# A change to a kernel

A Trainium2 kernel in Tile. Each change is traced through the code before it is run; then its result is given, and at the end why.

## The inputs

From the reference program:

~~~python
D_MODEL = 1024
BATCH = 1
SEQ = 1024
DEPTH = 1
EPS = 1e-6
A_HEAD_DIM = 64
A_HEADS_PER_GROUP = 4
A_GROUPS = ((128, 1), (512, 4), (2048, 16))
A_HEADS = A_HEADS_PER_GROUP * len(A_GROUPS)
A_WIDTH = A_HEADS * A_HEAD_DIM
A_OUT = A_HEADS_PER_GROUP * A_HEAD_DIM
A_ROT_DIM = A_HEAD_DIM // 4
A_ROPE_THETA = 500000.0
B_HEADS = 8
B_NOPE = 64
B_ROPE = 32
B_QK = B_NOPE + B_ROPE
B_V = 64
B_Q_RANK = 512
B_KV_RANK = 256
B_ROPE_THETA = 10000.0
B_BLOCK = 128
B_OUT = B_HEADS * B_V
D_FF = 4 * D_MODEL
IN_A = 3 * A_WIDTH
IN_B = B_Q_RANK + B_KV_RANK + B_ROPE
IN_G = 2 * D_MODEL
IN_TOTAL = IN_A + IN_B + IN_G
kernel_name = "hybrid_dilated_swa_mla_block"
_drawn_inputs = setup_inputs
def setup_inputs(seed: int = 0) -> dict:
    key = jax.random.key(seed)
    ks = jax.random.split(key, 18)
    f = jnp.float32
    def w(k, shape):
        return jax.random.normal(k, shape, f) * (shape[0] ** -0.5)
    def gain(k, n):
        return 1.0 + 0.05 * jax.random.normal(k, (n,), f)
    return {
        "x": jax.random.normal(ks[0], (BATCH, SEQ, D_MODEL), f),
        "norm_mix_pre": gain(ks[1], D_MODEL),
        "w_in": w(ks[2], (D_MODEL, IN_TOTAL)),
        "b_gate": 0.02 * jax.random.normal(ks[3], (IN_G,), f),
        "mla_q_norm": gain(ks[4], B_Q_RANK),
        "mla_w_uq": w(ks[5], (B_Q_RANK, B_HEADS * B_QK)),
        "mla_kv_norm": gain(ks[6], B_KV_RANK),
        "mla_w_ukv": w(ks[7], (B_KV_RANK, B_HEADS * (B_NOPE + B_V))),
        "w_o_a": w(ks[8], (A_OUT, D_MODEL)),
        "w_o_b": w(ks[9], (B_OUT, D_MODEL)),
        "w_out": w(ks[10], (D_MODEL, D_MODEL)),
        "norm_mix_post": gain(ks[11], D_MODEL),
        "norm_mlp_pre": gain(ks[12], D_MODEL),
        "w_ff1": w(ks[13], (D_MODEL, D_FF)),
        "w_ff2": w(ks[14], (D_FF, D_MODEL)),
        "norm_mlp_post": gain(ks[15], D_MODEL),
    }
def setup_inputs(seed=0):
    import zlib
    import numpy as np
    out = dict(_drawn_inputs(seed))
    spreads = {}
    factors = {'b_gate': 8.0}
    for name, (base, spread) in spreads.items():
        noise = np.random.default_rng([zlib.crc32(name.encode()), seed]).standard_normal(out[name].shape)
        drawn = base * np.exp(spread * noise) if base else spread * noise
        out[name] = __import__('jax').numpy.asarray(drawn.astype(out[name].dtype))
    for name, factor in factors.items():
        out[name] = (out[name] * factor).astype(out[name].dtype)
    return out
~~~

## The kernel

This version passes the check below. Parts that the changes do not touch are left out, as marked.

~~~python
from contextlib import ExitStack
import numpy as np
import concourse.bass as bass
import concourse.tile as tile
from concourse import mybir
from concourse.masks import make_identity
from concourse._compat import with_exitstack
F32 = mybir.dt.float32
F32R = mybir.dt.float32r
AF = mybir.ActivationFunctionType
ALU = mybir.AluOpType
AX = mybir.AxisListType
P = 128
S = 1024
D = 1024
KT = D // P
TT = S // P
EPS = 1e-6
BIG = 3.0e38
NEG = -1.0e30
HA = 64
NJ = 4
NQK = 384
QR, KVR, ROPE = 512, 256, 32
BH, BQK, BV = 8, 96, 64
A_SCALE = HA ** -0.5
B_SCALE = BQK ** -0.5
DFF = 4096
def f32(ap):
    return ap.bitcast(F32)
class Filler:
    def __init__(self, gen):
        self.gen, self.credit = gen, 0.0
    def run(self, ns):
        self.credit += ns
        while self.credit > 0 and self.gen is not None:
            try:
                self.credit -= next(self.gen)
            except StopIteration:
                self.gen = None
    def upto(self, there):
        while self.gen is not None and not there():
            try:
                next(self.gen)
            except StopIteration:
                self.gen = None
        self.credit = 0.0
@with_exitstack
def tile_hybrid_block(ctx: ExitStack, tc: tile.TileContext, a: dict):
    nc = tc.nc
    V, C, G, PE, SP = nc.vector, nc.scalar, nc.gpsimd, nc.tensor, nc.sync
    def pool(stack, name, side="left", **kw):
        return stack.enter_context(tc.tile_pool(name=name, bufs=1, side=side, reuse_waits="tile", **kw))
    def psum_pool(stack, name):
        return stack.enter_context(tc.tile_pool(name=name, bufs=1, space=bass.MemoryType.PSUM, reuse_waits="tile"))
    ctx.enter_context(tc.manual_schedule())
    const = pool(ctx, "const")
    dram = ctx.enter_context(tc.tile_pool(name="dram", bufs=1, space=bass.MemoryType.DRAM))
    zg = [dram.tile([P, S], F32, name=f"zg{i}") for i in range(2 * KT)]
    hd = [dram.tile([P, D], F32, name=f"hd{i}") for i in range(TT)]
    ud = [dram.tile([P, S], F32, name=f"ud{i}") for i in range(DFF // P)]
    st_ps = ExitStack()
    ps = [psum_pool(st_ps, "psP")]
    def wide(name, tag="w", bufs=1):
        return ps[0].tile([P, 1024], F32, tag=tag, name=name, bufs=bufs)
    nbank = {}
    def bank(name, tag="n", bufs=None):
        return ps[0].tile([P, 512], F32, tag=tag, name=name, bufs=bufs or nbank[tag])
    def split(hi, lo, src, sub=None):
        C.copy(hi, src)
        (sub or V).tensor_sub(lo, src, f32(hi))
    def mm3(out, lhs, rhs, first, last):
        (lh, ll), (rh, rl) = lhs, rhs
        PE.matmul(out, lh, rh, start=first, stop=False)
        PE.matmul(out, lh, rl, start=False, stop=False)
        PE.matmul(out, ll, rh, start=False, stop=last)
    class Seven:
        def __init__(self, fetch, b, first, rest, parts, tmp, work, nz=4):
            self.load, self.b, self.first, self.rest, self.parts = fetch, b, first, rest, parts
            self.tmp, self.work, self.nz = tmp, work, nz
            self.raw, self.ops, self.s1 = {}, {}, {}
        def fetch(self, u, *es):
            for e in es:
                self.raw[u, e] = self.load(u, e)
        def blocks(self, u):
            return [self.raw[u, e][:, c:c + 512] for e in range(2) for c in (0, 512)]
        def take(self, u, name, src):
            self.ops[name, u] = self.parts(src)
        def first_parts(self, u):
            self.take(u, "a11", self.raw[u, 0][:, :512])
            self.take(u, "a12", self.raw[u, 0][:, 512:])
        def times(self, out, u, name, b, first, last):
            wh, wl = self.ops.pop((name, u))
            for k in range(4):
                c = slice(k * P, (k + 1) * P)
                bh, bl = self.b[b](k)
                PE.matmul(out, wh[:, c], bh, start=first and k == 0, stop=False, skip_group_check=True)
                PE.matmul(out, wh[:, c], bl, start=False, stop=False, skip_group_check=True)
                PE.matmul(out, wl[:, c], bh, start=False, stop=k == 3, skip_group_check=True)
        def p1(self, u):
            z = bank("ps_z1", "n", self.nz)
            self.times(z, u, "a11", "b11", True, True)
            self.s1[u] = [z]
        def keep1(self, u):
            self.s1[u].append(self.work())
            C.copy(self.s1[u][1], self.s1[u][0])
        def p2(self, u):
            self.times(self.s1[u][0], u, "a12", "b21", False, True)
        def sums(self, u, new=None):
            a11, _, a21, a22 = self.blocks(u)
            new = new or self.tmp
            s1, s2 = new(), new()
            V.tensor_add(s1, a21, a22)
            V.tensor_sub(s2, s1, a11)
            return s1, s2
        def sum_parts(self, u, s1, s2):
            self.take(u, "s2", s2)
            self.take(u, "s1", s1)
        def all_parts(self, u, x):
            if x:
                self.take(u, "a11", self.raw[u, 0][:, :512])
            s1, s2 = self.sums(u)
            yield
            self.sum_parts(u, s1, s2)
            yield
            if x:
                self.take(u, "a12", self.raw[u, 0][:, 512:])
            yield from self.late_parts(u, s2)
        def late_parts(self, u, s2):
            a11, a12, a21, a22 = self.blocks(u)
            s3, s4 = self.tmp(), self.tmp()
            V.tensor_sub(s3, a11, a21)
            V.tensor_sub(s4, a12, s2)
            yield
            self.take(u, "s3", s3)
            self.take(u, "s4", s4)
            yield
            self.take(u, "a22", a22)
            yield
# ... lines 140 to 168 left out
    HD = KT // 2
    gpre = const.tile([P, KT], F32, name="gpre")
    SP.dma_start(gpre, a["g_pre"])
    ident = const.tile([P, P], F32, name="ident")
    make_identity(nc, ident)
    mhalf = const.tile([P, TT], F32, name="mhalf")
    G.memset(mhalf, -0.5)
    ones = const.tile([P, 1], F32, name="ones")
    G.memset(ones, 1.0)
    bgate = const.tile([P, 2 * KT], F32, name="bgate")
    glat = const.tile([P, 6], F32, name="glat")
    r = const.tile([P, TT], F32, name="r")
    rkv = const.tile([P, TT], F32, name="rkv")
    rq = const.tile([P, TT], F32, name="rq")
    r1 = const.tile([P, TT], F32, name="r1")
    r2 = const.tile([P, TT], F32, name="r2")
    kpe = const.tile([P, TT, ROPE], F32, name="kpe")
    def rsqrt(out, v):
        G.tensor_tensor(out, v, mhalf[:, :v.shape[1]], op=ALU.pow)
    vd = dram.tile([S, 6 * 192], F32, name="vd")
    rx = [dram.tile([192, S], F32, name=f"rx{i}") for i in range(2)]
    nx = dram.tile([1152, S], F32, name="nx")
    lat = [dram.tile([P, S], F32, name=f"lat{i}") for i in range(6)]
    st_oA, st_oB = ExitStack(), ExitStack()
    oA_pool = pool(st_oA, "oA", "right")
    oA = oA_pool.tile([P, 2, S], F32, name="oA")
    oA4 = [oA[:, i, c:c + 512] for i in range(2) for c in (0, 512)]
    st_x = ExitStack()
    X = {}
    def open_x(*names):
        for n in names:
            px_ = pool(st_x, f"x_{n}", "right")
            X[n] = [px_.tile([P, HD, 512], F32R, name=f"x_{n}{c}") for c in "hl"]
    open_x("b21", "b22", "t1", "b11")
    QUARTER = {(0, 0): "b11", (0, 1): "t1", (1, 0): "b21", (1, 1): "b22"}
# ... lines 204 to 206 left out
    pwk = pool(st_p, "pwk")
    pop = pool(st_p, "pop")
    st_0 = ExitStack()
    p0 = pool(st_0, "p0", "right")
    xrow = [p0.tile([P, D], F32, name=f"xrow{t}") for t in range(TT)]
    rbc = p0.tile([P, 2, 512], F32, name="rbc")
    vos = oA.rearrange("p k t -> p (k t)")
    G.memset(vos[:, :1728], 1.0)
    def fetch_p(src):
        raw = praw.tile([P, 1024], F32, tag="raw", name="raw_p", bufs=4)[:, :src.shape[-1]]
        SP.dma_start(raw, src)
        return raw
    def op_p(src, sub=G):
        n = src.shape[-1]
        hi, lo = [pop.tile([P, 512], F32R, tag="op", name="op_p", bufs=17)[:, :n] for _ in range(2)]
        split(hi, lo, src, sub)
        return hi, lo
    def work_p():
        return oA4.pop() if last_unit else pwk.tile([P, 512], F32, tag="wk", name="wk", bufs=16)
    def tmp_p():
        return ptS.tile([P, 512], F32, tag="tS", name="tS_p", bufs=8)
    halves = [slice(0, 512), slice(512, S)]
    NV = (384, 416)
    xraw, wv = [], {}
    last_unit = []
    def fetch_v(i, m):
        n = 2 * NV[i]
        wv[i, m] = fetch_p(a[f"w_v{i + 1}"][:, m * n:(m + 1) * n])
    def parts_v(i, m):
        n = NV[i]
        raw = wv.pop((i, m))
        return [op_p(raw[:, c:c + n]) for c in (0, n)]
    row = lambda t: SP.dma_start(xrow[t], a["x"][t * P:(t + 1) * P, :])
    for k in range(KT):
        xraw.append([work_p() for _ in halves])
# ... lines 242 to 252 left out
    ss = const.tile([P, TT], F32, name="ss")
    def square(t):
        if t % 2:
            C.activation(xrow[t], xrow[t], AF.Square, accum_out=ss[:, t:t + 1])
        else:
            V.tensor_tensor_reduce(out=xrow[t], in0=xrow[t], in1=xrow[t], scale=1.0, scalar=0.0,
                                   op0=ALU.mult, op1=ALU.add, accum_out=ss[:, t:t + 1])
    w1, w2 = [], []
    for k in range(KT):
        i, kk = divmod(k, HD)
        for j in range(2):
            hi, lo = X[QUARTER[i, j]]
            C.activation(hi[:, kk], xraw[k][j], AF.Copy, scale=gpre[:, k:k + 1])
            V.scalar_tensor_tensor(lo[:, kk], xraw[k][j], gpre[:, k:k + 1], f32(hi[:, kk]),
                                   op0=ALU.mult, op1=ALU.subtract)
            if k % 2 == 0 and j == 0:
                w1 += parts_v(0, k // 2)
        if k > 1:
# ... lines 271 to 275 left out
    def project(tiles, out, w, n):
        for k in range(KT):
            for t in tiles:
                hi, lo = X[QUARTER[k // HD, t // HD]]
                c = slice(t % HD * P, t % HD * P + P)
                mm3(out[t][:, :n], (hi[:, k % HD, c], lo[:, k % HD, c]), w[k], k == 0, k == KT - 1)
    def store_v(t, pp, i, scale):
        vo = vos[:, t % 3 * 576:t % 3 * 576 + 576]
        v4 = vo.rearrange("p (c u d) -> p c u d", c=3, u=3)
        C.activation(v4[:, :, 0:3:2, :], pp[:, :384].rearrange("p (c e d) -> p c e d", c=3, e=2), AF.Copy, scale=scale)
        SP.dma_start(vd[t * P:(t + 1) * P, i * 576:i * 576 + 576], vo)
# ... lines 287 to 314 left out
    def store_2(t, scale):
        store_v(t, out2[t], 1, scale)
        C.activation(kpe[:, t, :], out2[t][:, 384:416], AF.Copy, scale=scale)
    NU = 17
# ... lines 319 to 353 left out
    def put(u, e, j, z):
        tok = halves[j]
        if u < 2:
            done[e, j] = z
            if (1 - e, j) in done:
                z1, z2 = done.pop((0, j)), done.pop((1, j))
                o = [tmp_p() for _ in range(4)]
                cos, sin = tabs[0][j], tabs[1][j]
# ... lines 362 to 372 left out
        if u < 6:
            n = (2 * (u - 2) + e) * P
            SP.dma_start(nx[n:n + P, tok], z)
        elif u < 9:
            i = min(u - 6, 1)
            if u < 8 and e == j:
                C.activation(sums[i][j], z, AF.Square)
            else:
# ... lines 381 to 391 left out
    def put_first(u, z):
        o = work_p()
        C.copy(o, z)
        put(u, 0, 0, o)
    proj.work, proj.first, proj.rest = work_p, put_first, put
    def mean_square(i, rank, out):
        pp = bank("ps_st", "n", 2)
        for t in range(TT):
            PE.matmul(pp[:, t:t + 1], sums[i][t // 4][:, t % 4 * P:t % 4 * P + P], ones, start=True, stop=True)
        V.tensor_scalar(out, pp[:, :TT], 1.0 / rank, EPS, op0=ALU.mult, op1=ALU.add)
        rsqrt(out, out)
# ... lines 403 to 441 left out
    def fetch(src, rp=pw, bufs=4):
        raw = rp.tile([P, 1024], F32, tag="raw", name="raw", bufs=bufs)
        m = src.shape[-1]
        SP.dma_start(raw[:, :m], src)
        return raw[:, :m]
    def parts(raw, tag="W", size=768, bufs=8, sub=G):
        m = raw.shape[-1]
        hi = pw.tile([P, size], F32R, tag=tag, name=f"{tag}h", bufs=bufs)
        lo = pw.tile([P, size], F32R, tag=tag, name=f"{tag}l", bufs=bufs)
        split(hi[:, :m], lo[:, :m], raw, sub)
        return hi, lo
    def parts_g(raw, sub=G):
        return parts(raw, "wg", 1024, 4, sub)
    def tokens(ap, g, b):
        if g == 0:
            return ap[:, b * P:(b + 1) * P]
        d = 4 if g == 1 else 8
        v = ap.rearrange("p (i d) -> p d i", d=d)
        if g == 1:
            return v[:, b // 2, (b % 2) * P:(b % 2 + 1) * P]
        return v[:, b, :]
    QT, KTt, vt = {}, {}, {}
    def load_qk(j, g):
        for s_, (d, tag) in enumerate(((QT, "Q"), (KTt, "K"))):
            t_ = pqk.tile([HA + 1, S], F32, tag=tag, name=tag, bufs=5)
            d[j, g] = t_
            u = 6 * j + 3 * s_ + g
            for i in range(2):
                SP.dma_start(t_[8 * i:8 * i + 8], rx[i][8 * u:8 * u + 8])
            SP.dma_start(t_[16:HA], nx[48 * u:48 * u + 48])
        chores.append(lambda: G.memset(KTt[j, g][HA:HA + 1], -1.0))
    def load_v(g, pr):
        t_ = pa.tile([P, TT, 192], F32, tag="v", name="v", bufs=3)
        vt[g, pr] = t_
        c = (2 * g + pr) * 192
        src = vd[:, c:c + 192]
        if g == 0:
            SP.dma_start(t_, src.rearrange("(b p) c -> p b c", p=P))
        elif g == 1:
            src = src.rearrange("(h p d) c -> p d h c", h=2, d=4)
            for d in range(4):
                SP.dma_start(t_[:, 2 * d:2 * d + 2], src[:, d])
        else:
            SP.dma_start(t_, src.rearrange("(p b) c -> p b c", b=TT))
    chores = []
    load_qk(0, 0)
    q_raw = {}
    Qtok = pb.tile([P, TT, BH * BQK], F32, name="Qtok")
    def fetch_q(i):
        o = (3072, 4096, 3072, 4608)[i]
        q_raw[i] = Qtok.rearrange("p t c -> p (t c)")[:, o:o + 1024].rearrange("p (k t) -> p k t", k=4)
        for k in range(4):
            SP.dma_start(q_raw[i][:, k], lat[2 + k][:, i * 256:(i + 1) * 256])
    def parts_q(i):
        qp = [pw.tile([P, 1024], F32R, tag="wg", name="qp", bufs=4).rearrange("p (k t) -> p k t", k=4) for _ in range(2)]
        split(*qp, q_raw.pop(i), G if i else V)
        return qp
    w_uq = [fetch(a["w_uq"][:, k * 768:k * 768 + 768]) for k in range(4)]
    fetch_q(0)
    madd, m01, padd, p01 = [pmask.tile([P, n], F32, name=f"mask{i}") for i, n in enumerate((256, 512, P, P))]
    cb = p1.tile([P, TT, 32], F32, name="cb")
    sb = p1.tile([P, TT, 32], F32, name="sb")
# ... lines 504 to 506 left out
    SP.dma_start(cb, a["cos_b"])
    SP.dma_start(sb, a["sin_b"])
    load_qk(0, 2)
    for t_, n in ((padd, "par_add"), (m01, "band_01"), (p01, "par_01")):
        SP.dma_start(t_, a[n])
    wuq = [parts(x, sub=V if i == 3 else G) for i, x in enumerate(w_uq)]
    while chores:
        chores.pop(0)()
    chores += [lambda: load_v(0, 0), lambda: load_v(1, 0), lambda: load_v(2, 0), lambda: load_qk(1, 0), lambda: load_qk(1, 1)]
    chores += [lambda x=x: SP.dma_start(*x) for x in leave]
    def band(b, n):
        return (64 if b == 0 else 0), (192 if b == n - 1 else 256)
    def other(ap, g, b):
        n = TT if g == 0 else 2
        bb = b if g == 0 else b % 2
        lo, hi = band(bb, n)
        t0 = bb * P - 64 + lo
        if g == 0:
            return ap[:, t0:t0 + hi - lo]
        return ap.rearrange("p (i d) -> p d i", d=4)[:, b // 2, t0:t0 + hi - lo]
    def rounded(j, g):
        qh = pr_.tile([HA, S], F32R, tag="qh", name="qh", bufs=2)
        kh = pr_.tile([HA, S], F32R, tag="kh", name="kh", bufs=2)
        (V.tensor_copy if j or g else C.copy)(qh, QT[j, g][0:HA])
        C.copy(kh, KTt[j, g][0:HA])
        return qh, kh
    mgs = {}
    def maxima(j, g, b0, qh, kh):
# ... lines 535 to 546 left out
        for b, dst, mask, m in todo:
            junk = pa.tile([P, 256], F32, tag="junk", name="junk", bufs=1)
            V.tensor_tensor_reduce(out=junk[:, :m], in0=dst, in1=mask, scale=1.0, scalar=-BIG,
                                   op0=ALU.add, op1=ALU.max, accum_out=mgs[j][:, g, b:b + 1])
    def shift_a(j, g):
        row = QT[j, 0][HA:HA + 1]
        for hf in range(2):
            pm = bank("ps_mT")
            for b in range(4):
                PE.transpose(pm[0:HA + 1, b * P:(b + 1) * P],
                             mgs[j][:, g, hf * 4 + b:hf * 4 + b + 1].to_broadcast([P, HA + 1]), ident)
            src = pm[HA:HA + 1, :]
            if g == 0:
                C.copy(row[:, hf * 512:hf * 512 + 512], src)
            else:
                d = 4 if g == 1 else 8
                mine = row.rearrange("p (i d) -> p i d", d=d)[:, :, hf * d // 2:(hf + 1) * d // 2]
                V.tensor_max(mine, src.rearrange("p (d i) -> p i d", d=d // 2), mine)
    def shifts(j):
        mgs[j] = pa.tile([P, 3, TT], F32, tag="mg", name="mg", bufs=2)
        for g in range(3):
            for n, b in enumerate(range(0, TT, 2 if g < 2 else 4)):
                if n == 0:
                    now = near.pop()
                maxima(j, g, b, *now)
                if b + 4 == TT and g < 2:
                    near.append(rounded(j, g + 1))
                if g and n == 1:
                    shift_a(j, g - 1)
                yield 420 if j else 800
        yield 800
        shift_a(j, 2)
        if j + 1 < NJ:
            near.append(rounded(j + 1, 0))
        yield 2500
        C.copy(QT[j, 1][HA:HA + 1], QT[j, 0][HA:HA + 1])
        V.tensor_copy(QT[j, 2][HA:HA + 1], QT[j, 0][HA:HA + 1])
    def attend_a(j):
        pr, e = divmod(j, 2)
        po = wide("ps_oA")
        seen = set()
        def pv(g, b, rhs, out, bk):
            PE.matmul(out, vt[g, pr][:, b, e * 64:e * 64 + P], rhs, start=bk not in seen, stop=False, skip_group_check=True)
            seen.add(bk)
        def scores(g, b0):
            pq = bank("ps_sA")
            pt = pa.tile([P, 512], F32, tag="pA", name="pA", bufs=4)
            q, k = QT[j, g], KTt[j, g]
            if g < 2:
                n = TT if g == 0 else 2
# ... lines 597 to 638 left out
        for g, b0 in [(g, b) for g in range(2) for b in range(0, TT, 2)] + [(2, 0), (2, 4)]:
            late.append((g, b0, scores(g, b0)))
            yield 420
            if len(late) > 2:
                values(*late.pop(0))
        for l in late:
            yield 420
            values(*l)
        mine, its = (slice(0, 64), slice(64, 128)) if e == 0 else (slice(64, 128), slice(0, 64))
        C.copy(oA[mine, pr], po[mine])
        if e == 0:
            Lp[0] = pw.tile([P, 1024], F32, tag="raw", name="Lp", bufs=4)
        V.tensor_copy(Lp[0][mine], po[its])
        if e == 1:
            L = Lp[0]
            def norm(c):
                n = slice(c, c + P)
                V.reciprocal(L[:, n], L[:, n])
                G.tensor_mul(oA[:, pr, n], oA[:, pr, n], L[:, n])
            chores.extend(lambda c=c: norm(c) for c in range(0, S, P))
    Lp = [None]
    kvh = pkv.tile([P, 2, S], F32R, name="kvh")
    kvl = pkv.tile([P, 2, S], F32R, name="kvl")
    def rope_b(v, c, s, n):
        t1 = p1.tile([P, n, 32], F32, tag="rb", name="rb1", bufs=2)
        t2 = p1.tile([P, n, 32], F32, tag="rc", name="rb2", bufs=1)
        G.tensor_mul(t1, v, c)
        G.tensor_mul(t2[:, :, 0:16], v[:, :, 16:32], s[:, :, 0:16])
        G.tensor_mul(t2[:, :, 16:32], v[:, :, 0:16], s[:, :, 16:32])
        G.tensor_add(v, t1, t2)
    NB = 5
    ready = []
    def query_steps():
# ... lines 672 to 688 left out
        for t in range(TT):
            i = t // 2
            if t % 2 == 0 and i + 1 < 4:
                qps.append(parts_q(i + 1))
            if t % 2 == 0 and i + 2 < 4:
                fetch_q(i + 2)
            if t == 5:
                wu.append(fetch(a["w_uk"]))
            if t == 6:
                wu.append(fetch(a["w_uv"]))
                wu[0] = parts_g(wu[0])
            for c in range(2 if t < 6 else 1):
                yield from four(t, c)
# ... lines 702 to 710 left out
        queries_b(0, 0)
        yield 430
        yield from four(7, 1)
        queries_b(0, 1)
        yield 430
        ready.append(True)
        yield 0
        wu[1] = parts_g(wu[1], V)
        yield 1300
        for b in range(NB):
            values_b(0, b, "n")
            yield 420
    ups = Filler(query_steps())
    def latents_kv():
        raws = [fetch(lat[i]) for i in range(2)]
        def times_r(j):
            pr = bank("ps_r")
            for t in range(4):
                PE.transpose(pr[:, t * P:(t + 1) * P], rkv[:, 4 * j + t:4 * j + t + 1].to_broadcast([P, P]), ident)
            for i in range(2):
                V.tensor_mul(raws[i][:, halves[j]], raws[i][:, halves[j]], pr)
        chores.extend(lambda j=j: times_r(j) for j in range(2))
        chores.extend(lambda i=i: split(kvh[:, i], kvl[:, i], raws[i], G) for i in range(2))
    NR = BQK + 1
    stK = ExitStack()
    KTh, KTl, QTh, QTl, mxp = [], [], [], [], []
    toks = halves
    wu = []
    pk_ = pool(stK, "pk")
    def open_b():
        mxp.append(pk_)
        for n, d, q in (("KTh", KTh, 2), ("KTl", KTl, 2), ("QTh", QTh, 1), ("QTl", QTl, 1)):
            d += [pk_.tile([NR, S], F32R, name=f"{n}{i}") for i in range(q)]
        for i in range(2):
            G.memset(f32(KTh[i][96:97]), -1.0)
            G.memset(f32(KTl[i][96:97]), 0.0)
        G.memset(f32(QTl[0][96:97]), 0.0)
    def third_b():
        pk_ = pool(stK, "pk3")
        for n, d in (("QTh", QTh), ("QTl", QTl)):
            d.append(pk_.tile([NR, S], F32R, name=f"{n}1"))
        G.memset(f32(QTl[1][96:97]), 0.0)
        for n, d, x in (("KTh", KTh, -1.0), ("KTl", KTl, 0.0)):
            d.append(pk_.tile([NR, S], F32R, name=f"{n}2"))
            G.memset(f32(d[2][96:97]), x)
    vB, vpool = {}, []
    def keys_b(pr, hf, tag="d"):
        tok = slice(hf * 512, hf * 512 + 512)
        pp = bank("ps_kB", tag)
        for k in range(2):
            o = slice(k * 512 + pr * P, k * 512 + pr * P + P)
            mm3(pp, (wu[0][0][:, o], wu[0][1][:, o]), (kvh[:, k, tok], kvl[:, k, tok]), k == 0, k == 1)
        def take(e):
            i = (2 * pr + e) % 3
            split(KTh[i][0:64, tok], KTl[i][0:64, tok], pp[e * 64:e * 64 + 64])
        return take
    def queries_b(h, hf):
        e = h % 2
        tok = slice(hf * 512, hf * 512 + 512)
        pq = bank("ps_qB", "d")
        for t in range(4):
            PE.transpose(pq[0:BQK, t * P:(t + 1) * P], Qtok[:, hf * 4 + t, h * BQK:(h + 1) * BQK], ident)
        split(QTh[e][0:BQK, tok], QTl[e][0:BQK, tok], pq[0:BQK])
    mx = {}
    def max_b(h, t):
        if t == 0:
            mx[h] = mxp[0].tile([P, 2, TT], F32, tag="mx", name="mx", bufs=2)
        for hf in range(2):
            pq = bank("ps_mB", "d")
            PE.matmul(pq, QTh[h % 2][0:BQK, t * P:(t + 1) * P],
                      KTh[h % 3][0:BQK, hf * 512:hf * 512 + 512], start=True, stop=True)
            V.reduce_max(mx[h][:, hf, t:t + 1], pq, axis=AX.X)
        if t == TT - 1:
            V.tensor_max(mx[h][:, 0], mx[h][:, 0], mx[h][:, 1])
    def shift_b(h, hf):
        pq = bank("ps_mBT", "d")
        for t in range(4):
            PE.transpose(pq[0:NR, t * P:(t + 1) * P], mx[h][:, 0, hf * 4 + t:hf * 4 + t + 1].to_broadcast([P, NR]), ident)
        C.copy(QTh[h % 2][96:97, hf * 512:hf * 512 + 512], pq[96:97])
    def kpe_b(hf):
        pq = bank("ps_kpe", "d")
        for t in range(4):
            PE.transpose(pq[0:ROPE, t * P:t * P + P], kpe[:, 4 * hf + t, :], ident)
        split(KTh[0][64:96, toks[hf]], KTl[0][64:96, toks[hf]], pq[0:ROPE])
        for x in (KTh, KTl):
            G.tensor_copy(x[1][64:96, toks[hf]], x[0][64:96, toks[hf]])
    def first_b():
        yield 0
        for t in range(TT):
            max_b(0, t)
            yield 0
        yield 0
        for hf in range(2):
            shift_b(0, hf)
        yield 0
    def values_b(bt, b, tag="d"):
        pp = bank("ps_vB", tag)
        for k in range(2):
            o = slice(k * 512 + bt * 256, k * 512 + bt * 256 + 256)
            tok = slice(b * P, (b + 1) * P)
            mm3(pp[:, :256], (kvh[:, k, tok], kvl[:, k, tok]), (wu[1][0][:, o], wu[1][1][:, o]), k == 0, k == 1)
        for u in range(2):
            i, bufs = (0, 2 * NB) if (b < NB if bt == 0 else u == 1 and 0 < b <= NB) else (1, 24 - 2 * NB)
            vtile = vpool[i].tile([P, 2, 192], F32R, tag="vB", name=f"vB_{bt}_{b}_{u}", bufs=bufs)
            vB[2 * bt + u, b] = vtile
            G.memset(f32(vtile[:, 0, 64:128]), 1.0)
            G.memset(f32(vtile[:, 1, 64:128]), 0.0)
            dst = vtile.rearrange("p s (c d) -> p s c d", d=64)[:, :, 0:3:2, :]
            src = pp[:, u * 128:u * 128 + 128].rearrange("p (e d) -> p e d", e=2)
            split(dst[:, 0], dst[:, 1], src)
    open_b()
    near = [rounded(0, 0)]
    for ns in shifts(0):
        ups.run(ns)
        if chores:
            chores.pop(0)()
    for j in range(NJ):
        if j + 1 < NJ:
            nxt = shifts(j + 1)
        else:
            ups.upto(lambda: ready)
            stR.close()
            vpool.append(pool(stK, "pv"))
            nxt = first_b()
        for i, ns in enumerate(attend_a(j)):
            if i == 5 and j + 1 < NJ:
                load_qk(j + 1, 2)
            if j + 2 < NJ and i in (8, 10):
                load_qk(j + 2, i // 2 - 4)
            ns = max(ns, next(nxt, 0))
            if j == 1 and i == 6:
                latents_kv()
            if j == 1 and i in (7, 11):
                load_v({7: 0, 11: 1}[i], 1)
            if chores and (j < 2 or i % 2 and i < 10):
                chores.pop(0)()
            ups.run(ns)
        if j == 1:
            load_v(2, 1)
        for ns in nxt:
            ups.run(ns)
# ... lines 852 to 859 left out
    oB = oB_pool.tile([P, 4, S], F32, name="oB")
# ... lines 861 to 863 left out
    def scores_b(h, b, hf, on_act):
# ... lines 865 to 867 left out
        pf = pm_.tile([P, 512], F32, tag="pf", name="pf", bufs=2)
        ph = pm_.tile([P, 512], F32R, tag="ph", name="ph", bufs=4)
        pl = pm_.tile([P, 512], F32R, tag="pl", name="pl", bufs=4)
        C.activation(pf, pq, AF.Exp, scale=B_SCALE)
        if on_act:
            C.copy(ph, pf)
        else:
            V.tensor_copy(ph, pf)
        G.tensor_sub(pl, pf, f32(ph))
        return ph, pl
    def end_b(h, hf, po):
        c = slice(hf * 512, hf * 512 + 512)
        mine, its = (slice(0, 64), slice(64, 128)) if h % 2 == 0 else (slice(64, 128), slice(0, 64))
        if h % 2 == 0 and hf == 0:
            LpB[h // 2] = pw.tile([P, 1024], F32, tag="raw", name="LpB", bufs=4)
        C.copy(oB[mine, h // 2, c], po[mine])
        V.tensor_copy(LpB[h // 2][mine, c], po[its])
    def norm_b(pr, c, n=P, rows=slice(0, P)):
        c = slice(c * n, c * n + n)
        V.reciprocal(LpB[pr][rows, c], LpB[pr][rows, c])
        if rows.stop == P:
            V.tensor_mul(oB[:, pr, c], oB[:, pr, c], LpB[pr][:, c])
    LpB, pos, take = {}, {}, {}
    late = []
    def values_times(h, b, hf, ph, pl):
        if b == 0:
            pos[h, hf] = bank("ps_oB", "o", 2)
        o = slice((h % 2) * 64, (h % 2) * 64 + P)
        vtile = vB[h // 2, b]
        mm3(pos[h, hf], (vtile[:, 0, o], vtile[:, 1, o]), (ph, pl), b == 0, b == TT - 1)
        if b == TT - 1:
            end_b(h, hf, pos[h, hf])
    w_o = []
    oh, ol = {}, {}
    def parts_out(i, src, hi, lo):
        oh[i], ol[i] = hi, lo
        split(hi, lo, src)
    def halves_out(i, src):
        for hf in range(2):
            hi, lo = [pw.tile([P, 768], F32R, tag="W", name="ohw", bufs=8)[:, :512] for _ in range(2)]
            parts_out((i, hf), src[:, hf * 512:hf * 512 + 512], hi, lo)
    def wg_out(i, steps):
        wg = [pw.tile([P, 1024], F32R, tag="wg", name="ohg", bufs=4) for _ in range(2)]
        steps.append(lambda: parts_out(2 + i, oB[:, i], *wg))
    for h in range(BH):
# ... lines 913 to 925 left out
        else:
            wg_out(1, side[6])
            side[11].append(lambda: halves_out(4, oB[:, 2]))
            side[0].append(lambda: w_o.append(fetch(a["w_o"][0])))
            side[3].append(lambda: w_o.append(parts(w_o.pop())))
            side[4].append(lambda: w_o.append(fetch(a["w_o"][1])))
            side[13].append(lambda: w_o.append(parts(w_o.pop())))
            for c in range(TT):
                side[3 + c + c // 3].append(lambda c=c: norm_b(3, c, rows=slice(0, 64)))
        if h == 5:
            wg_out(0, side[5])
# ... lines 937 to 939 left out
        if h == 0:
            for i, d in enumerate((KTh, KTl)):
                side[7 + 4 * i].append(lambda d=d: C.copy(d[2][64:96], f32(d[0][64:96])))
            for b in range(NB, TT):
                side[b - NB].append(lambda b=b: values_b(0, b))
            for c in range(TT):
                side[TT + c].append(lambda: chores.pop(0)())
        if h == 2:
            for b in range(TT):
                side[2 * b + 1].append(lambda b=b: values_b(1, b))
        if h > 1:
            if not odd:
                for c in range(5):
                    side[11 + c].append(lambda c=c: norm_b(h // 2 - 1, c))
# ... lines 954 to 956 left out
        for i in range(2 * TT):
# ... lines 958 to 962 left out
            if len(late) > 3:
                values_times(*late.pop(0))
    for l in late:
        values_times(*l)
# ... lines 967 to 978 left out
    last_h = pg.tile([P, S], F32R, name="last_h")
    last_l = pg.tile([P, S], F32R, name="last_l")
    oh[5], ol[5] = last_h, last_l
    def signal(f, hf):
        tok = slice(hf * 512, hf * 512 + 512)
        sg = []
        for i in range(2):
            s_ = pg.tile([P, 512], F32, tag="sg", name="sg", bufs=12)
            SP.dma_start(s_, zg[2 * f + i][:, tok])
            sg.append(s_)
        return sg
    def sigmoids(f):
        for hf in range(2):
            for i, s_ in enumerate(sgs[f, hf]):
                C.activation(s_, s_, AF.Sigmoid, bias=bgate[:, i * KT + f:i * KT + f + 1])
    def parts_w(raw):
        hi, lo = [pg.tile([P, 768], F32R, tag="wo", name="wog", bufs=4) for _ in range(2)]
        split(hi, lo, raw, G)
        return hi, lo
# ... lines 998 to 1007 left out
    acth = act_pool.tile([P, KT, S], F32R, name="acth")
    actl = act_pool.tile([P, KT, S], F32R, name="actl")
    st_wo = ExitStack()
    pwo = pool(st_wo, "pwo", "right")
    def parts_o(raw, p, bufs, sub=G):
        hi = p.tile([P, 1024], F32R, tag="wo", name="woh", bufs=bufs)
        lo = p.tile([P, 1024], F32R, tag="wo", name="wol", bufs=bufs)
        split(hi, lo, raw, sub)
        return [(hi[:, :512], lo[:, :512]), (hi[:, 512:], lo[:, 512:])]
    def product(pp, f, hf, ks, w, first, last):
        tok = slice(hf * 512, hf * 512 + 512)
        for k in ks:
            c = slice(k * P, (k + 1) * P)
            o = (oh[k, hf], ol[k, hf]) if k == 4 else (oh[k][:, tok], ol[k][:, tok])
            mm3(pp, (w[0][:, c], w[1][:, c]), o, k == first, k == last)
    def mix(f, hf, pa_, pb_):
        tok = slice(hf * 512, hf * 512 + 512)
        sg = sgs.pop((f, hf))
        for i, pp in enumerate((pa_, pb_)):
            V.tensor_mul(sg[i], pp, sg[i])
        V.tensor_add(sg[0], sg[0], sg[1])
        C.copy(acth[:, f, tok], sg[0])
        G.tensor_sub(actl[:, f, tok], sg[0], f32(acth[:, f, tok]))
    wo = []
    pend = []
    def finish(f, w, pp):
        for hf in range(2):
            product(pp[hf][1], f, hf, range(5, 6), w, 2, 5)
            mix(f, hf, *pp[hf])
# ... lines 1037 to 1069 left out
    gain = pq_.tile([P, D], F32, name="gain")
    SP.dma_start(gain, a["g_mlp"].partition_broadcast(P))
    HF = DFF // 2 // P
    NOP = 17
    def fetch_f(src, p=None, tag="raw", bufs=4):
        raw = (p or pq_).tile([P, 1024], F32, tag=tag, name="raw_f", bufs=bufs)
        SP.dma_start(raw, src)
        return raw
    def op_parts(src, sub=G):
        hi = pq_.tile([P, 512], F32R, tag="op", name="oph", bufs=NOP)
        lo = pq_.tile([P, 512], F32R, tag="op", name="opl", bufs=NOP)
        split(hi, lo, src, sub)
        return hi, lo
    stO = ExitStack()
    po_ = pool(stO, "po")
    gpost = po_.tile([P, D], F32, name="gpost")
    sq = const.tile([P, 4, TT], F32, name="sq")
    SP.dma_start(gpost, a["g_post"].partition_broadcast(P))
    h1 = [po_.tile([P, 512], F32, name=f"h1_{t}") for t in range(TT)]
    wo1 = []
    xts = {}
    def out_mm(nh, t, w):
        tok = slice(t * P, (t + 1) * P)
        pp = bank("ps_mix", "n", 4)
        for k in range(KT):
            mm3(pp, (acth[:, k, tok], actl[:, k, tok]), w[k], k == 0, k == KT - 1)
        return pp
    def mean_rsqrt(out, i, t):
        s1 = slice(t, t + 1)
        V.tensor_scalar(sq[:, i, s1], sq[:, i, s1], 1.0 / D, EPS, op0=ALU.mult, op1=ALU.add)
        rsqrt(out[:, s1], sq[:, i, s1])
    def junk():
        return po_.tile([P, D], F32, tag="junk", name="junk2")
    def residual(t, pp, eng):
        s1 = slice(t, t + 1)
        o = po_.tile([P, 512], F32, tag="o2", name="o2", bufs=1)
        V.scalar_tensor_tensor(h1[t], h1[t], r1[:, s1], gpost[:, :512], op0=ALU.mult, op1=ALU.mult)
        eng.tensor_add(xts[t][:, :512], h1[t], xts[t][:, :512])
        V.scalar_tensor_tensor(o, pp, r1[:, s1], gpost[:, 512:], op0=ALU.mult, op1=ALU.mult)
        V.tensor_add(xts[t][:, 512:], o, xts[t][:, 512:])
        C.activation(junk(), xts[t], AF.Square, accum_out=sq[:, 2, s1])
        SP.dma_start(hd[t], xts[t])
    def norm_h(t):
        V.scalar_tensor_tensor(xts[t], xts[t], r2[:, t:t + 1], gain, op0=ALU.mult, op1=ALU.mult)
    def turn_h(t, xt):
        pt = wide("ps_hT", bufs=2)
        for k in range(KT):
            PE.transpose(pt[:, k * P:(k + 1) * P], xt[:, k * P:(k + 1) * P], ident)
        return pt.rearrange("p (k t) -> p k t", k=KT)
    def keep(t, src, k0=0):
        tok = slice(t * P, (t + 1) * P)
        C.copy(acth[:, k0:, tok], src[:, k0:])
        return lambda: V.tensor_sub(actl[:, k0:, tok], src[:, k0:], f32(acth[:, k0:, tok]))
    for t in range(TT):
        pp = out_mm(0, t, wo)
        if t == TT - 1:
            for i in range(2):
                wo1 += parts_o(fetch_o[i], pwo, 8, V)
        C.copy(h1[t], pp)
        C.activation(pp, pp, AF.Square, accum_out=sq[:, 0, t:t + 1])
        if t in (1, 3):
# ... lines 1131 to 1135 left out
    def fetch_x(t):
        xts[t] = fetch_f(a["x"][t * P:(t + 1) * P, :], tag="x")
    def tmp(tag="tS", bufs=8):
        return pw_.tile([P, 512], F32, tag=tag, name=tag, bufs=bufs)
    def work():
        return tmp("wk", 7)
    def act_tile():
        return pq_.tile([P, 512], F32, tag="uo", name="uo", bufs=4)
    def half(i, j):
        tok = slice(j * 512, j * 512 + 512)
        return lambda k: (acth[:, i * HD + k, tok], actl[:, i * HD + k, tok])
    def relu2(f, e, j, z):
        o = act_tile()
        V.scalar_tensor_tensor(o, z, 0.0, z, op0=ALU.max, op1=ALU.mult)
        SP.dma_start(ud[f + e * HF][:, j * 512:j * 512 + 512], o)
    def out_1(f, z):
        o = act_tile()
        C.activation(o, z, AF.Relu)
        def square():
            V.tensor_mul(o, o, o)
            SP.dma_start(ud[f][:, :512], o)
        return square
# ... lines 1158 to 1163 left out
    def whole_b(b, i):
        tk = slice(b * P, (b + 1) * P)
        r_ = sq4(tmp())
        G.tensor_add(r_, f32(acth[:, i * HD:(i + 1) * HD, tk]), f32(actl[:, i * HD:(i + 1) * HD, tk]))
        return r_
    def copy_12(src):
        t3 = sq4(tmp())
        C.copy(t3, src[:, :HD])
        return t3
    def spread(t, src, t3, r11, r21):
# ... lines 1174 to 1189 left out
    for t in range(TT + 4):
# ... lines 1191 to 1202 left out
        if 3 <= t < TT + 3:
            src = turn_h(t - 3, xts.pop(t - 3))
            turned[t - 3] = src
            if t > TT and t - 3 > HD + 1:
                b12.append(copy_12(src))
            low = keep(t - 3, src, 0 if t - 3 < HD else HD)
# ... lines 1209 to 1211 left out
        if 1 <= t <= TT:
            residual(t - 1, pps.pop(t - 1), V if loads else G)
        if low and t < TT:
            low()
        if t == TT:
# ... lines 1217 to 1220 left out
            Th = [pT_.tile([P, HD, 512], F32R, name=f"Th{i}") for i in range(3)]
            Tl = [pT_.tile([P, HD, 512], F32R, name=f"Tl{i}") for i in range(3)]
# ... lines 1223 to 1232 left out
        if 1 <= t <= TT:
            mean_rsqrt(r2, 2, t - 1)
        if low and t == TT:
            low()
        if TT <= t:
            if t == TT + 3:
                outs = [out_1(f, ff1.s1[f][0]) for f in range(4)]
            again = spread(t - 4, turned.pop(t - 4), b12.pop(0), *again)
            if t == TT:
                ff1.sum_parts(0, *ff1.sums(0, work))
            if low and t > TT:
                low()
            for out in outs:
# ... lines 1246 to 1255 left out
    CHUNKS = [[0]] + [[c, c + 1] for c in range(1, HF - 1, 2)] + [[HF - 1]]
    NCH = len(CHUNKS) - 1
    ru, rw, ts, tt = {}, {}, {}, {}
    ops2 = {}
    def fetch_2(c, i):
        if i < 2 * len(CHUNKS[c]):
            f = CHUNKS[c][i // 2] + (i % 2) * HF
            even = c % 2 == 0
            ru[c, i] = fetch_f(ud[f], *((pq_, "x") if even else (p2_, "ru")))
            rw[c, i] = fetch_f(a["w_ff2"][f * P:(f + 1) * P, :], *((pq_, "raw") if even else (p2_, "rw")))
    ORDER = (1, 6, 5, 2, 3, 7, 4)
# ... lines 1267 to 1293 left out
    NOW = 10
    steps2 = [(c, n) for c in range(NCH) for n in ORDER]
    def ready_2(i):
# ... lines 1297 to 1300 left out
        src = [parts_2(c, n, p) for p in range(len(CHUNKS[c]))]
        right = (pq_, "op", NOP) if c == 0 and n in (1, 6) else (p2_, "opw", NOW)
        todo = []
        for p in range(len(src)):
            for x, (q, tag, bufs), eng in zip(src[p], ((pq_, "op", NOP), right), (V, G)):
                hi = q.tile([P, 512], F32R, tag=tag, name="oph", bufs=bufs)
                lo = q.tile([P, 512], F32R, tag=tag, name="opl", bufs=bufs)
                C.copy(hi, x)
                todo.append((eng, hi, lo, x))
            ops2[c, n, p] = [(t_[1], t_[2]) for t_ in todo[-2:]]
# ... lines 1311 to 1334 left out
    R1, R5, R6 = [p2_.tile([P, HD, 512], F32, name=f"R{i}") for i in (1, 5, 6)]
    R23, R47 = [p2_.tile([P, HD, D], F32, name=f"R{i}") for i in (23, 47)]
    R = {1: R1, 5: R5, 6: R6, 2: R23[:, :, :512], 3: R23[:, :, 512:], 4: R47[:, :, :512], 7: R47[:, :, 512:]}
# ... lines 1338 to 1340 left out
    def product_2(c, n, b, py, first=True):
        for p in range(len(CHUNKS[c])):
            (lh, ll), (rh, rl) = ops2[c, n, p]
            col = slice(b * P, (b + 1) * P)
            out = py[:, (b % 2) * 512:(b % 2) * 512 + 512]
            for l, r_, e in ((lh, rh, 0), (lh, rl, 1), (ll, rh, 2)):
                PE.matmul(out, l[:, col], r_, start=first and p == 0 and e == 0, stop=p == len(CHUNKS[c]) - 1 and e == 2,
                          skip_group_check=True)
    sf = const.tile([P, 3, TT], F32, name="sf")
    hres = {}
    def end_sum(t, y, h=None):
        j = p2_.tile([P, D], F32, tag="junk", name="j2")
        c = slice(0, D) if h is None else slice(h * 512, h * 512 + 512)
        C.activation(j[:, c], y[:, c], AF.Square, accum_out=sf[:, h or 0, t:t + 1])
    def end_scale(t):
        s1 = slice(t, t + 1)
        if t == TT - 1:
            V.tensor_add(sf[:, 0, s1], sf[:, 0, s1], sf[:, 1, s1])
        V.tensor_scalar(sf[:, 0, s1], sf[:, 0, s1], 1.0 / D, EPS, op0=ALU.mult, op1=ALU.add)
        rsqrt(sf[:, 2, s1], sf[:, 0, s1])
    def end_norm(t, c):
        y = ys[t]
        V.scalar_tensor_tensor(y[:, c], y[:, c], sf[:, 2, t:t + 1], gain[:, c], op0=ALU.mult, op1=ALU.mult)
    def end_store(t, c, eng):
        y = ys[t]
        eng.tensor_add(y[:, c], y[:, c], hres[t][:, c])
        SP.dma_start(a["out"][t * P:(t + 1) * P, c], y[:, c])
    def both(eng, x, y):
        eng.tensor_add(x, x, y)
    uo, wo2 = {}, {}
    def parts_u(c, j):
        n = slice(j * 512, j * 512 + 512)
        uo[j] = [op_parts(ru[c, i][:, n], V) for i in range(2)]
    def parts_w2(c):
        for i in range(2):
            for nh in range(2):
                x = rw[c, i][:, nh * 512:nh * 512 + 512]
                hi, lo = [p2_.tile([P, 512], F32R, tag="opw", name="oph", bufs=NOW) for _ in range(2)]
                split(hi, lo, x, G)
                wo2[i, nh] = hi, lo
    for i, (c, n) in enumerate(steps2):
# ... lines 1382 to 1385 left out
        for j in range(2):
# ... lines 1387 to 1391 left out
            if c:
                V.tensor_add(acc, acc, py2)
            elif j:
                V.tensor_copy(acc, py2)
            else:
                C.copy(acc, py2)
            next(more, None)
        if k < 4:
# ... lines 1400 to 1426 left out
        py = wide("ps_y", bufs=4)
# ... lines 1428 to 1450 left out
def _tables():
    pos = np.arange(S, dtype=np.float32)
    def cs(theta, rot):
        half = rot // 2
        inv = np.float32(theta) ** (-(np.arange(half, dtype=np.float32) * np.float32(2.0) / np.float32(rot)))
        ang = (pos[:, None] * inv.astype(np.float32)[None, :]).astype(np.float64)
        c, s = np.cos(ang).astype(np.float32), np.sin(ang).astype(np.float32)
        lay = lambda x: np.ascontiguousarray(x.reshape(TT, P, rot).transpose(1, 0, 2))
        return c, s, lay(np.concatenate([c, c], 1)), lay(np.concatenate([-s, s], 1))
    ca, sa = cs(500000.0, 16)[:2]
    _, _, cb, sb = cs(10000.0, ROPE)
    rot = np.stack([np.tile(x.T, (P // 8, 1)) for x in (ca, sa)])
# ... lines 1463 to 1467 left out
    return {
        "rot_a": rot, "cos_b": cb, "sin_b": sb,
        "band_add": np.where(band, f(0), f(NEG)).astype(f),
        "band_01": np.tile(band.astype(f), (1, 2)),
# ... lines 1472 to 1474 left out
def _kmajor(w, n):
    k, m = w.shape
    return np.ascontiguousarray(w.reshape(k // P, P, m // n, n).transpose(2, 1, 0, 3).reshape(m // n, P, (k // P) * n))
def _layout(i):
# ... lines 1479 to 1482 left out
    cols = np.arange(w_in.shape[1])
    base = [s * 768 + (g * 4 + j) * HA for j in range(NJ) for s in range(2) for g in range(3)]
    x1, x2, rest = [np.concatenate([cols[b + c:b + e] for b in base]) for c, e in ((0, 8), (8, 16), (16, HA))]
    units = []
# ... lines 1487 to 1512 left out
def kernel(**inputs):
# ... lines 1514 to 1517 left out
    for name, v in _layout({k: np.asarray(v) for k, v in inputs.items()}).items():
        arrays[f"in_{name}"] = v
        aps[name] = nc.dram_tensor(f"in_{name}", v.shape, mybir.dt.from_np(v.dtype), kind="ExternalInput").ap()
    aps["out"] = nc.dram_tensor("out_0", (S, D), F32, kind="ExternalOutput").ap()
# ... lines 1522 to 1526 left out
~~~

## The check

Each version is built for the chip and then run in the instruction-level simulator with its race detector on. The run must end, and the outputs must be finite and agree with the reference within bounds. A version can fail by a data race, a semaphore race, a deadlock, NaN or inf, wrong values, a read of memory that it has not written, or a refusal by the build. The simulator fills memory that was never written with NaN and refuses most reads of bytes that still belong to an earlier tile. Tile gives a tile its slot at its first write; tiles of one tag take their slots in the order in which the code first writes them, while other ready work may be reordered; a deadlock over slots is found when the kernel is built.

## Change 1, to the kernel above

~~~diff
--- before.py
+++ after.py
@@ -562,6 +562,8 @@
                 d = 4 if g == 1 else 8
                 mine = row.rearrange("p (i d) -> p i d", d=d)[:, :, hf * d // 2:(hf + 1) * d // 2]
                 V.tensor_max(mine, src.rearrange("p (d i) -> p i d", d=d // 2), mine)
+    def rows(j, g):
+        C.copy(QT[j, g][HA:HA + 1], QT[j, 0][HA:HA + 1])
     def shifts(j):
         mgs[j] = pa.tile([P, 3, TT], F32, tag="mg", name="mg", bufs=2)
         for g in range(3):
@@ -579,8 +581,9 @@
         if j + 1 < NJ:
             near.append(rounded(j + 1, 0))
         yield 2500
-        C.copy(QT[j, 1][HA:HA + 1], QT[j, 0][HA:HA + 1])
-        V.tensor_copy(QT[j, 2][HA:HA + 1], QT[j, 0][HA:HA + 1])
+        if not j:
+            rows(j, 1)
+            rows(j, 2)
     def attend_a(j):
         pr, e = divmod(j, 2)
         po = wide("ps_oA")
@@ -714,8 +717,8 @@
         queries_b(0, 1)
         yield 430
         ready.append(True)
-        yield 0
-        wu[1] = parts_g(wu[1], V)
+        yield 840
+        wu[1] = parts_g(wu[1])
         yield 1300
         for b in range(NB):
             values_b(0, b, "n")
@@ -796,6 +799,7 @@
             G.tensor_copy(x[1][64:96, toks[hf]], x[0][64:96, toks[hf]])
     def first_b():
         yield 0
+        yield 0
         for t in range(TT):
             max_b(0, t)
             yield 0
@@ -833,6 +837,8 @@
             vpool.append(pool(stK, "pv"))
             nxt = first_b()
         for i, ns in enumerate(attend_a(j)):
+            if i in (2, 5) and j:
+                rows(j, i // 2)
             if i == 5 and j + 1 < NJ:
                 load_qk(j + 1, 2)
             if j + 2 < NJ and i in (8, 10):
@@ -842,7 +848,7 @@
                 latents_kv()
             if j == 1 and i in (7, 11):
                 load_v({7: 0, 11: 1}[i], 1)
-            if chores and (j < 2 or i % 2 and i < 10):
+            if chores and (j < 2 or i % 2 and 2 * j - 4 < i < 10):
                 chores.pop(0)()
             ups.run(ns)
         if j == 1:
~~~

### Trace

1. Hunks in order.
 - New `rows(j, g)`: ScalarE copy of row `HA` (partition 64) of `QT[j, 0]` into `QT[j, g]`.
 - The tail of `shifts(j)` now does these copies only for j = 0. The group 2 copy moves from VectorE to ScalarE.
 - `query_steps`: `yield 0` becomes `yield 840`, and the subtraction for `wu[1]` moves from V to G (pool `pw`, tag `wg`).
 - `first_b` gains a second leading `yield 0`.
 - Main loop: for j > 0, `rows(j, 1)` runs at i = 2 and `rows(j, 2)` at i = 5.
 - Chore condition for j ≥ 2: was odd i < 10, now odd i with `2 * j - 4 < i < 10`.

2. `rows` against its readers. `attend_a` issues `scores` and then yields: i = 0..3 are (0,0), (0,2), (0,4), (0,6); i = 4..7 are (1,0)..(1,6); i = 8, 9 are (2,0), (2,4). Two `late` yields follow, i = 10, 11. Is row 64 of `QT[j, 1]` written before its first score? Its copy is issued at i = 2 and the first reader is at i = 4. For `QT[j, 2]` the copy is at i = 5 and the reader at i = 8. The source row is final, because `for ns in nxt` exhausts `shifts(j)` before `attend_a(j)` starts. These rows are covered by a printed write ahead of each read.

3. Q slots. Tag `Q` has 5 buffers. Numbering tiles 3j+g, `load_qk(j + 1, 2)` brings number 3j+5, which reuses the slot of 3j, that is `QT[j, 0]`. In the loop body `rows(j, i // 2)` at i = 5 stands before `load_qk(j + 1, 2)`, so the last read of `QT[j, 0]` precedes the new tile in code order, and Tile makes the DMA wait for it. `load_qk(j + 2, 0)` at i = 8 reuses `QT[j, 1]` after its scores at i ≤ 7. `load_qk(j + 2, 1)` at i = 10 reuses `QT[j, 2]` after i = 9. No cycle arises from the moved copies.

4. Legality of `rows`: float32 SBUF to SBUF, one partition, both starting at 64. ScalarE reads and writes SBUF, and the element alignment is unchanged from the removed lines. For j = 0 both copies still come before `attend_a(0)`.

5. `yield 840`. `upto` stops once `ready` holds and sets credit to 0, discarding the yielded value if it drove the generator there. Then j = 3, i = 0 adds 420, runs `parts_g(wu[1])` and gets 1300, leaving -880. i = 1 gives -460, i = 2 gives -40, i = 3 gives 380 and runs `values_b(0, 0, "n")`. The remaining four run at i = 4..7. If `ready` had been reached earlier, the larger yield only moves `values_b` later, so `vpool` is not indexed sooner than before. The GpSimd subtraction reads `raw` and `f32(hi)`, both in SBUF, with no PSUM operand. The `wg` order stays `wu[0]`, then `wu[1]`.

6. `first_b` now has 2 + 8 + 1 + 1 = 12 yields, against 12 calls of `next(nxt, 0)` for i = 0..11. `max_b(0, 0..7)` falls at i = 2..9 and the two `shift_b` calls at i = 11. Everything is issued before the loop ends, and `for ns in nxt` merely finishes the generator.

7. Chore condition. For j = 2, `0 < i < 10` with i odd gives 1, 3, 5, 7, 9: five pops, as before. For j = 3, `2 < i < 10` gives 3, 5, 7, 9: four pops where there were five. What is queued then?

8. At the end of `attend_a(1)` eight `norm` chores are appended (`range(0, S, P)`); call them n0..n7. In j = 1 the earlier additions are three `load_qk` memsets and four from `latents_kv`. From i = 5 the counts after each pop are 0, 3, 2, 2, 1, 1, 0, taking the list as empty before. The size of `leave` is in left-out lines, but any backlog would only push later chores further back.

9. j = 2: `load_qk(3, 2)` at i = 5 appends `G.memset(KTt[3, 2][HA:HA + 1], -1.0)`; call it M. Pops: i = 1 n0, i = 3 n1, i = 5 n2, i = 7 n3, i = 9 n4. Left for j = 3: n5, n6, n7, M. `j + 1 < NJ` and `j + 2 < NJ` are false in j = 3, so no load is added.

10. j = 3 before the change: i = 1 n5, i = 3 n6, i = 5 n7, i = 7 M. M was issued just before `scores(2, 0)` at i = 8. After the change: i = 3 n5, i = 5 n6, i = 7 n7, i = 9 M. `scores(2, 0)` is issued when the generator resumes to produce i = 8, and `scores(2, 4)` before the body of i = 9. Both therefore precede M in code order.

11. Who else writes row 64 of `KTt[3, 2]`? `load_qk` fills `t_[8 * i:8 * i + 8]` for two i and `t_[16:HA]`, hence rows 0..63. Only M writes row 64. `rows` writes QT alone. Does `scores` read that row? It takes `q, k = QT[j, g], KTt[j, g]`; its matmul lines are left out. The tiles have `HA + 1` rows so that the shift row meets -1, and no other printed use of the shift row or of the -1 row exists. The read thus includes row 64.

12. What does it find? `KTt[3, 2]` is number 11 of tag `K`, in the slot of number 6, `KTt[2, 0]`, whose row 64 still holds the older tile's -1.0. Those bytes belong to an earlier tile and were not written under the new name. Tile derives dependencies from code order, so M becomes a write after the read; it cannot be pulled ahead of it.

13. The later count: M still leaves at i = 9, so the list is empty before the eight norms of j = 3, and the eight pops from `side[TT + c]` match. No Python error intervenes.

14. Weighing: the copies, the yields and the engine move close. The lost pop at j = 3, i = 1 puts the -1 row of `KTt[3, 2]` after its two score steps on every schedule. The forecast is a refused read of bytes still belonging to an earlier tile, at `scores(2, 0)` of head 3. Numerically the stale -1.0 could even be right, but the simulator refuses the read first.

Verdict before the run: it reads memory that it has not written, or goes out of bounds (chance of passing: 4 in 100).

### Result

The version read memory that it had not written, or went out of bounds.

~~~text
RuntimeError: Attempt to read data for sbuf tensor K_4769 (id: 776) accessed memory that's potentially conflicting with
  - K_4102 (line 466, id: 669)
~~~

## Trying a fix

Steps 9 to 12 found it: K_4769 is likely `KTt[3, 2]`, K_4102 the older tile in its slot; line 466 is likely the shared allocation. The narrowed chore condition delays M. A repair must issue M before `scores(2, 0)`; running it beside its load keeps the norms' new pacing.

~~~diff
--- before.py
+++ after.py
@@ -842,4 +842,6 @@
             if i == 5 and j + 1 < NJ:
                 load_qk(j + 1, 2)
+                if j + 2 == NJ:
+                    chores.pop()()
             if j + 2 < NJ and i in (8, 10):
                 load_qk(j + 2, i // 2 - 4)
~~~

At j = 2, i = 5 the list ends with M, so `chores.pop()()` writes row 64 long before head 3 scores. The norms keep their places: n5, n6, n7 leave at i = 3, 5, 7 of j = 3, and i = 9 finds an empty list, so eight remain for the later pops. GpSimd may wait for the slot's last scores at i = 3, which are already issued, so no cycle is expected. A fault hidden in left-out lines remains the main risk. Chance of passing: 88 in 100.

The patched version passed the check.

The run confirms the cause, and the check meets no second fault behind it; the patched version was not run on a chip. The patch cures the fault: row 64 of `KTt[3, 2]` is written before `scores(2, 0)`. It gives up spacing at i = 5 of head 2, where M and n2 are now issued in one body, and keeps every hunk of the change. Issuing the memset inside `load_qk` would also put it before the score; that form was not run.

## Why change 1 failed

A row that the loads leave out does not count as written by the new tile until its own write, here the memset, is issued, whatever the slot held before. The refusal of bytes still owned by an earlier tile is the checker's rule, shown by the message. Before the change the first pop of head 3, at i = 1, protected these lines: it took n5, so the memset left at i = 7, ahead of its first reader.

On a chip (not run) the printed code points to no harm. Every K tile gets -1.0 in that row and the loads leave it alone, so the old bytes equal the missing ones. Only the checker objects.

The trace in hindsight. The forecast was right, and by the true cause. Step 10 decided it, and the counts in steps 8 and 9 recount correctly. Step 11 has one false clause, "no other printed use of the shift row": `V.tensor_max(mine, ..., mine)` in `shift_a` reads it, and `rows` copies it. The finding does not depend on that clause. Step 8 took the list as empty although `leave` is left out; the passing kernel supports this, because one surplus chore would already have put M at i = 9 there. Step 11 inferred the read of row 64 from tile shape, as the matmul lines of `scores` are left out; the refusal, and the pass of the patched version, which only issues M earlier, settle that doubt. Step 14's remark that the stale value could be right also agrees with the printed code.

To carry over. When a change removes or moves a pop of a queue of deferred work, or adds an item to it, number the items still queued and compare each deferred write's new turn with its first reader, above all a memset that fills the one row the loads leave out.
